# A change to a kernel

A Trainium2 kernel in Tile. Each change is traced through the code before it is run; then its result is given, and at the end why.

## The inputs

From the reference program:

~~~python
D_MODEL = 1024
BATCH = 1
SEQ = 1024
DEPTH = 2
CHUNK = 64
N_EVEN = (DEPTH + 1) // 2
N_ODD = DEPTH // 2
EPS = 1e-6
S5_WIDTH = D_MODEL
S5_GROUP = 16
S5_GROUPS = S5_WIDTH // S5_GROUP
S5_STATE = 64
RET_HEADS = 8
RET_DK = D_MODEL // (2 * RET_HEADS)
RET_DV = D_MODEL // RET_HEADS
RET_QK = RET_HEADS * RET_DK
RET_WIDTH = RET_HEADS * RET_DV
ROPE_BASE = 10000.0
AB_IN = 2 * S5_WIDTH + 2 * RET_QK + 2 * RET_WIDTH
AB_MIX = S5_WIDTH + RET_WIDTH
CONV_WIDTH = D_MODEL
CONV_K = 31
C_IN = 3 * CONV_WIDTH
kernel_name = 'hybrid_s5_retention_conformer_conv'
_drawn_inputs = setup_inputs
def setup_inputs(seed: int = 0) -> dict:
    key = jax.random.key(seed)
    ks = jax.random.split(key, 24)
    f32 = jnp.float32
    nrm = lambda k, shape, s: jax.random.normal(k, shape, f32) * s
    G, N, H = S5_GROUPS, S5_STATE, S5_GROUP
    a_re = -0.5 + nrm(ks[4], (N_EVEN, G, N), 0.01)
    a_im = math.pi * jnp.arange(N, dtype=f32)[None, None, :] + nrm(ks[5], (N_EVEN, G, N), 0.01)
    log_dt = jax.random.uniform(ks[6], (N_EVEN, G), f32, math.log(1e-3), math.log(1e-1))
    return {
        'x': nrm(ks[0], (BATCH, SEQ, D_MODEL), 1.0),
        'norm_g': 1.0 + nrm(ks[1], (DEPTH, D_MODEL), 0.01),
        'final_g': 1.0 + nrm(ks[2], (D_MODEL,), 0.01),
        'w_in_ab': nrm(ks[3], (N_EVEN, D_MODEL, AB_IN), D_MODEL ** -0.5),
        's5_a_re': a_re,
        's5_a_im': a_im,
        's5_log_dt': log_dt,
        's5_b_re': nrm(ks[7], (N_EVEN, G, N, H), (2.0 * H) ** -0.5),
        's5_b_im': nrm(ks[8], (N_EVEN, G, N, H), (2.0 * H) ** -0.5),
        's5_c_re': nrm(ks[9], (N_EVEN, G, H, N), (2.0 * N) ** -0.5),
        's5_c_im': nrm(ks[10], (N_EVEN, G, H, N), (2.0 * N) ** -0.5),
        's5_d': nrm(ks[11], (N_EVEN, S5_WIDTH), 1.0),
        's5_glu_w': nrm(ks[12], (N_EVEN, S5_WIDTH, S5_WIDTH), S5_WIDTH ** -0.5),
        's5_glu_b': nrm(ks[13], (N_EVEN, S5_WIDTH), 0.01),
        'w_out_ab': nrm(ks[14], (N_EVEN, AB_MIX, D_MODEL), AB_MIX ** -0.5),
        'w_in_c': nrm(ks[15], (N_ODD, D_MODEL, C_IN), D_MODEL ** -0.5),
        'conv_w': nrm(ks[16], (N_ODD, CONV_K, CONV_WIDTH), CONV_K ** -0.5),
        'conv_b': nrm(ks[17], (N_ODD, CONV_WIDTH), 0.01),
        'conv_ln_g': 1.0 + nrm(ks[18], (N_ODD, CONV_WIDTH), 0.01),
        'conv_ln_b': nrm(ks[19], (N_ODD, CONV_WIDTH), 0.01),
        'w_out_c': nrm(ks[20], (N_ODD, CONV_WIDTH, D_MODEL), CONV_WIDTH ** -0.5),
    }
def setup_inputs(seed=0):
    import zlib
    import numpy as np
    out = dict(_drawn_inputs(seed))
    spreads = {}
    factors = {'norm_g': 5.542,
     'final_g': 30.85,
     's5_a_re': 64.0,
     's5_a_im': 50.504,
     's5_log_dt': 51.168,
     's5_b_re': 64.0,
     's5_b_im': 64.0,
     's5_c_re': 64.0,
     's5_c_im': 64.0,
     's5_glu_b': 8.0,
     'conv_b': 8.0,
     'conv_ln_g': 49.534,
     'conv_ln_b': 47.93}
    for name, (base, spread) in spreads.items():
        noise = np.random.default_rng([zlib.crc32(name.encode()), seed]).standard_normal(out[name].shape)
        drawn = base * np.exp(spread * noise) if base else spread * noise
        out[name] = __import__('jax').numpy.asarray(drawn.astype(out[name].dtype))
    for name, factor in factors.items():
        out[name] = (out[name] * factor).astype(out[name].dtype)
    return out
~~~

## The kernel

This version passes the check below. Parts that the changes do not touch are left out, as marked.

~~~python
import math
from contextlib import ExitStack, nullcontext, contextmanager
from itertools import chain
import numpy as np
import concourse.bass as bass
import concourse.tile as tile
from concourse import mybir
from concourse.masks import make_identity
F32 = mybir.dt.float32
F32R = mybir.dt.float32r
I32 = mybir.dt.int32
AF = mybir.ActivationFunctionType
# ... lines 13 to 15 left out
P = 128
D = 1024
T = 1024
KB = 8
HALF = 512
NH = 8
EPS = 1e-6
CONV_K = 31
MAGIC = 12582912.0
N0, HOLD = 4, 2
WARM = 14
# ... lines 27 to 33 stand in the diff
LANES = 2
ORDER = (
# ... lines 36 to 48 left out
    ('SP', ('t_d', 2), ('wf_k1', 0)),
    ('Pool', ('cs2_1', 0), ('te7_1_0', 1)),
    ('Pool', ('s2q0_0', 1), ('cq_1', 5)),
    ('PE', ('mm_oc0_1_0', 6), ('mm_oc1_1_0', 8)),
# ... lines 53 to 70 stand in the diff
    ('Activation', ('gu2_1', 0), ('rs_7_0', 0)),
# ... lines 72 to 78 stand in the diff
    ('DVE', ('ysl1_0', 0), ('gu2_3', 0)),
    ('DVE', ('ysl3_0', 0), ('gu2_2', 0)),
)
def s5_order():
    seq = []
# ... lines 84 to 99 left out
def mv(ap):
    return ap.rearrange("p (a c) -> p c a", a=LANES)
def un(ap):
    return ap.rearrange("p (c a) -> p a c", a=LANES)
def nat(ap):
    return ap.rearrange("p (a c) -> p a c", a=LANES)
V_NG0, V_NG1, V_FG, V_GLUB, V_CB, V_LNG, V_LNB = range(7)
class Halves:
    def __init__(self, tiles):
        self.tiles = [t[:].rearrange("p (k n) -> p k n", k=KB // 2) for t in tiles]
    def __getitem__(self, i):
        p, kb, n = i
        return self.tiles[kb // (KB // 2)][p, kb % (KB // 2), n]
class Trunk:
    TAPS = (5, 5)
    def __init__(self, ctx, tc, A, out, dbg=None):
        self.ctx, self.tc, self.nc, self.A, self.out = ctx, tc, tc.nc, A, out
        self.dbg = dbg or {}
    def pool(self, name, bufs=1, space=None, stack=None, side=None):
        kw = {"space": space} if space is not None else {}
        if side is not None:
            kw["side"] = side
        if space is not DRAM:
            kw["reuse_waits"] = "tile"
        return (stack or self.ctx).enter_context(self.tc.tile_pool(name=name, bufs=bufs, **kw))
    def bank(self, name, aux=True):
        p = self.ps_aux if aux else self.ps_mm
        return p.tile([P, HALF], F32, name=name, tag="aux" if aux else "mm")
    def vec(self, which, kb):
        return self.vecs[:, which * KB + kb: which * KB + kb + 1]
    def plan(self):
# ... lines 131 to 145 stand in the diff
        seq += [(q, f"glu{i}") for i, q in enumerate(glu)]
        def wo(h):
            return [q for nb in range(8) for q in ((A["w_out"][nb], f"wos{nb}_{h}"),
                                                   (A["w_out"][8 + nb], f"wor{nb}_{h}"))]
# ... lines 150 to 160 left out
    def wnext(self, name, ahead=2):
        assert self.wseq[self.wgot][1] == name, (self.wseq[self.wgot][1], name)
        for i in range(self.wgot, min(self.wgot + ahead + 1, len(self.wseq))):
            if i not in self.wissued:
                self.wissued[i] = self.wload(*self.wseq[i])
        self.wgot += 1
        return self.wissued.pop(self.wgot - 1)
    def wahead(self, n):
        for i in range(self.wgot, self.wgot + n):
            if i not in self.wissued:
                self.wissued[i] = self.wload(*self.wseq[i])
# ... lines 172 to 175 left out
        tiles = None
        for tiles in self.wload_pieces(src, name, [D], [self.nc.vector if name[:2] in LO_V or name[:3] in LO_V else self.nc.gpsimd]):
# ... lines 178 to 184 left out
        wf = self.wp.tile([P, D], F32, name=f"wf_{name}", tag="wf", bufs=3)
        wh = self.wp.tile([P, KB, P], F32R, name=f"wh_{name}", tag="wh", bufs=3)
# ... lines 187 to 190 left out
            tiles = [self.op_tile(self.opA, "A1", f"wl{i}_{name}") for i in range(2)]
# ... lines 192 to 194 left out
        wl = self.wp.tile([P, KB, P], F32R, name=f"wl_{name}", tag="wl", bufs=3)
# ... lines 196 to 200 left out
        wf = self.wp.tile([P, D], F32, name=f"wf_{name}", tag="wf", bufs=3)
        wh = self.wp.tile([P, KB, P], F32R, name=f"wh_{name}", tag="wh", bufs=3)
        wl = self.wp.tile([P, KB, P], F32R, name=f"wl_{name}", tag="wl", bufs=3)
# ... lines 204 to 212 left out
    def mm3(self, ps, w, kb, x, start, stop, more=False):
        nc = self.nc
        wh, wl = w
        xh, xl = x
        xh, xl = mv(xh), mv(xl)
# ... lines 218 to 221 left out
    def gemm(self, ps, w, xs, hold=None):
        seq = [(w, xs, kb) for kb in range(KB)]
        self.gemm_seq(ps, seq, hold)
    def gemm_seq(self, ps, seq, hold=None):
# ... lines 226 to 230 left out
    def op_tile(self, pool, tag, name):
        return pool.tile([P, HALF], F32R, name=name, tag=tag)
    def run(self):
        tc, nc, A = self.tc, self.nc, self.A
        self.ps_mm = self.pool("ps_mm", 3, PSUM)
        self.cp = self.pool("cp")
        self.wp = self.pool("wp")
        self.opA = self.pool("opA", 16)
        self.dram = self.pool("dram", 1, DRAM)
        self.ident = self.cp.tile([P, P], F32, name="ident")
        make_identity(nc, self.ident)
        self.ones = self.cp.tile([P, P], F32, name="ones")
# ... lines 243 to 255 left out
        self.gs_d = dt("gs_d", [D, T])
        self.gr_d = dt("gr_d", [D, T])
        self.yn_d = dt("yn_d", [D, T])
# ... lines 259 to 264 stand in the diff
                self.layer0_front(st)
            with ExitStack() as st:
                self.ps_aux = self.pool("ps_aux", 5, PSUM, stack=st)
                self.retention(st)
        with ExitStack() as st:
            self.layer0_back_and_layer1(st)
        self.order(s5_order() + list(ORDER))
    def order(self, pairs):
# ... lines 273 to 279 left out
            key = i.engine.name, t.tensor.name.rsplit("_", 1)[0]
            n = seen[key] = seen.get(key, -1) + 1
            byname[(*key, n)] = i
        for engine, late, early in pairs:
            self.tc.add_manual_dep(byname[(engine, *late)], byname[(engine, *early)].name, mybir.DependencyInfo(
                mybir.DependencyClass.NoSync, mybir.DependencyReason.DATA), reason="order")
    def layer0_front(self, st):
        tc, nc, A = self.tc, self.nc, self.A
        sp = self.pool("s5c", 1, stack=st)
        uv = self.pool("uv", 1, stack=st)
        early, aux = ExitStack(), ExitStack()
        self.ps_aux = self.pool("ps_aux0", 5, PSUM, stack=aux)
        ev = self.pool("ev", 1, stack=early)
        xs = [[None] * KB for _ in range(2)]
# ... lines 294 to 308 left out
        for _ in range(WARM):
            nc.tensor.matmul(idle[:, :P], self.ones[:], self.ones[:], start=True, stop=True)
        acc = [self.bank(f"ss{h}") for h in range(2)]
        wp = [self.wload_pieces(*self.wseq[0], [256, 768], [nc.vector, nc.vector]),
              self.wload_pieces(*self.wseq[1], [D], [nc.gpsimd])]
        w2 = [next(w) for w in wp]
        self.wgot = 2
        xhs = []
        for kb in range(KB):
# ... lines 318 to 336 left out
        for kb in range(KB):
            with self.tc.issue_after(split.ins), self.tc.issue_after(xhs[min(2 * kb + 5, 2 * KB - 1)].ins):
                squares(kb)
        self.xs = xs
        u01 = [[self.bank(f"mm_u{nb}_{h}", aux=nb == 1 or h == 1) for h in range(2)] for nb in range(2)]
        for kb in range(KB):
# ... lines 343 to 350 left out
        self.Rtok = self.mid.tile([P, 8], F32, name="Rtok")
# ... lines 352 to 365 left out
        for kb in range(1, KB):
# ... lines 367 to 376 left out
            def evac(h, ps):
                r = self.R[:, h * HALF:(h + 1) * HALF]
                o = ut[:, ::-1, h * 64:(h + 1) * 64].rearrange("p j (a m) -> p j a m", a=LANES)
                with self.tc.issue_after(self.u_evac[0].ins) if nb == 1 else nullcontext():
                    self.u_evac[nb] = nc.vector.tensor_tensor(
                        o, ps[:].rearrange("p (m j a) -> p j a m", j=8, a=LANES),
                        r.rearrange("p (a m j) -> p j a m", j=8, a=LANES), op=ALU.mult)
# ... lines 384 to 389 left out
        def gate_block(nb, w, dst):
            gt = uv.tile([P, T], F32, name=f"gt_{nb}", tag="ut", bufs=2)
            def evac(h, ps):
                c = slice(h * HALF, (h + 1) * HALF)
                nc.vector.tensor_tensor(nat(gt[:, c]), un(ps[:]), nat(self.R[:, c]), op=ALU.mult)
                nc.scalar.activation(gt[:, c], gt[:, c], AF.Silu)
            scaled(nb, w, f"g{nb}", evac)
            k = nb % 8
            nc.scalar.dma_start(dst[k * P:(k + 1) * P], gt[:])
        for nb in range(3):
            u_block(nb)
        with self.tc.issue_after(xdma.ins), self.tc.issue_after(r_diag.ins):
            zero = ev.tile([P, P], F32, name="zero")
# ... lines 403 to 408 stand in the diff
        u_block(4)
        self.s5_turned(ev)
        early.close()
        self.s5 = self.pool("s5w", 1, stack=st)
        self.s5_first = self.s5_load(0)
        for nb in range(5, 8):
            u_block(nb)
# ... lines 416 to 421 stand in the diff
                self.s5_states(B)
                if B:
# ... lines 424 to 435 stand in the diff
                       bufs=1 if nb == 0 else 3)
# ... lines 437 to 439 left out
        elif nb < KB - 1:
# ... lines 441 to 445 left out
    def chained(self, made, last=None):
        for ins in made:
            if last is not None:
                self.tc.add_manual_dep(ins.ins, last.ins.name, mybir.DependencyInfo(
                    mybir.DependencyClass.NoSync, mybir.DependencyReason.DATA), reason="chained")
            last = ins
        return last
# ... lines 453 to 465 left out
    def rsqrt(self, dst, src, scale=1.0, pool=False):
# ... lines 467 to 474 left out
    def spread_split(self, ps, r4, pool, name, slots=(("dg", 1), ("sq", 1)), low_scalar=False):
        v, nb = self.nc.vector, r4.shape[1]
        parts = pool.tile([P, 2, nb], F32R, name=f"{name}_hl", tag="hl", bufs=2)
# ... lines 478 to 491 left out
    def spread(self, ps, r4, pool, name, tag="dg", bufs=1, more=()):
# ... lines 493 to 500 left out
    def wide_rsqrt(self, ps, pool, name, scale=1.0, table=None):
        nc, v = self.nc, self.nc.vector
        y, half = (pool.tile([P, HALF], F32, name=f"{name}_{tag}", tag=tag, bufs=1) for tag in ("dg", "sq"))
# ... lines 504 to 514 left out
        ps = self.bank(f"{name}_R")
# ... lines 516 to 518 left out
    def rstd(self, parts, pool, name, idle=0):
# ... lines 520 to 522 left out
        ps = self.bank(f"{name}_ps", aux=not idle)
        self.token_sums([(ps, a) for a in parts])
        if idle:
            wait = self.bank(f"{name}_wait", aux=False)
            with self.tc.issue_after(self.last_stat.ins):
                for _ in range(idle):
                    self.last_idle = nc.tensor.matmul(wait[:, :P], self.ones[:], self.ones[:], start=True, stop=True)
        r4 = pool.tile([P, 4], F32, name=f"{name}_r4", tag="r4", bufs=2)[:, :nb]
        self.rsqrt(r4, ps[:, 0:64 * nb].rearrange("p (b x) -> p b x", x=64)[:, :, 0], 1.0 / D)
        rp = self.bank(f"{name}_R", aux=not idle)
# ... lines 533 to 539 left out
    def s5_params(self, sp, tp):
        nc, A = self.nc, self.A
        v = nc.vector
        n_ = [0]
        NP = 32
        def t(shape=(NP,), dt=F32, keep=None):
            n_[0] += 1
            if keep:
                return sp.tile([P, *shape], dt, name=keep)
            return tp.tile([P, *shape], dt, name=f"s5t{n_[0]}", tag=f"s5t_{'x'.join(map(str, shape))}_{dt}",
                           bufs=4 if shape[0] in (3, 4, 8) else 8)
        def ts(o, a, s1, op0, s2=None, op1=None):
            if s2 is None:
                v.tensor_scalar(o[:], a, s1, None, op0=op0)
# ... lines 554 to 557 left out
            return eng.tensor_tensor(o, a, b, op=op)
        def load(name, shape, pool=sp):
            q = pool.tile([P, *shape], F32, name=f"s5_{name}")
            nc.sync.dma_start(q[:], A[name])
            return q
        prm = load("s5_prm", (3, NP))
        are, aim, ldt = prm[:, 0, :], prm[:, 1, :], prm[:, 2, :]
        br, bi = load("s5_br", (NP, 16), tp), load("s5_bi", (NP, 16), tp)
        self.cr, self.nci = load("s5_cr", (NP, 16)), load("s5_ci", (NP, 16))
        self.bd = [sp.tile([P, NP, 32], F32, name=f"s5_bd{c}") for c in "ri"]
        for q in self.bd:
            nc.gpsimd.memset(q[:], 0.0)
        self.dd = load("s5_dd", (8, 16))
        self.m01 = load("s5_m01", (P,))
        v.tensor_scalar(self.nci[:], self.nci[:], -1.0, None, op0=ALU.mult)
        def expf(x_ap, keep=None):
            x = t()
            ts(x, x_ap, -87.33, ALU.max, 88.37, ALU.min)
            k = t()
# ... lines 577 to 593 left out
        live = t()
# ... lines 595 to 643 left out
        def cmul(orr, oi, ar, ai, brr, bii, shape, eng=v):
# ... lines 645 to 662 left out
        self.r8 = t(keep="s5_r8")
# ... lines 664 to 717 left out
        x2 = [tp.tile([P, 2, NP, 16], F32, name=f"s5bb{i}", tag="sq", bufs=2) for i in range(2)]
        x1 = [x2[i // 2][:, i % 2] for i in range(4)]
        gp = nc.gpsimd
# ... lines 721 to 724 left out
        tt(self.bb[0][:], x1[0], x1[1], ALU.subtract, gp)
        tt(self.bb[1][:], x1[2], x1[3], ALU.add, gp)
    def big(self, name, tag, bufs):
        return self.s5.tile([P, 4, P], F32, name=name, tag=tag, bufs=bufs)
    def outer(self, B, o_r, o_i, ar, ai, br, bi, view, op_r=ALU.subtract, op_i=ALU.add):
# ... lines 730 to 736 stand in the diff
    def s5_bank(self, tag, B):
        return self.ps_s5.tile([P, HALF], F32, name=f"{tag}_{B}", tag=tag)
    def s5_turned(self, pool):
        nc = self.nc
        self.pt_d = self.dram.tile([2, 2, P, P], F32, name="pt_d")
        ps = self.bank("turn")
        for c in range(2):
# ... lines 744 to 750 stand in the diff
            for g in range(2):
                r = slice(64 * g, 64 * g + 64)
                with self.tc.issue_after(copied.ins):
                    nc.scalar.copy(q[r, :, 16 * g:16 * g + 16], t[r])
# ... lines 755 to 769 left out
        for bank, t in ((pr, ptr), (pi, pti)):
# ... lines 771 to 779 left out
    def s5_tables(self, B):
        nc, w = self.nc, self.s5
        gp, v = nc.gpsimd, nc.vector
# ... lines 783 to 787 left out
        vt = lambda ap: ap.rearrange("p q (a b) -> p q a b", b=16)
        ea = lambda t: t[:, 0:8, qs].rearrange("p a q -> p q a").unsqueeze(3).broadcast_to([P, 4, 8, 16])
        eb = lambda t: t[:, 0:16, qs].rearrange("p b q -> p q b").unsqueeze(2).broadcast_to([P, 4, 8, 16])
        made = [self.outer(B, Tc[:], Ts[:], ea(self.e2[0]), ea(self.e2[1]), eb(self.e1[0]), eb(self.e1[1]), vt)]
        W3 = w.tile([P, 2, 4, 9 * 16], F32, name=f"W3_{B}", tag="W3", bufs=2)
        made.append(self.outer(B, W3[:, 0], W3[:, 1], pj(self.pr), pj(self.pi), bj(self.cr), bj(self.nci), vm,
                           ALU.add, ALU.subtract))
        self.s5_last = self.chained(chain(*made), self.s5_last)
        R8 = self.big(f"R8_{B}", "R8", 1)
        for q in range(4):
            nc.scalar.mul(R8[:, q, :], self.m01[:], self.r8[:, 4 * B + q:4 * B + q + 1])
        self.s5_tab[B] = W3, Tc, Ts, R8, self.s5_w2(B)
    def s5_load(self, B):
        U = self.s5.tile([P, 8, P], F32, name=f"U_{B}", tag="U", bufs=2)
        with self.tc.issue_after(self.pt_load.ins) if B == 1 else nullcontext():
            self.u_load = self.nc.sync.dma_start(U[:], self.u_d[B].rearrange("j h g m -> (j h) g m"))
        return U
    def s5_states(self, B):
        nc, w = self.nc, self.s5
        gp, v = nc.gpsimd, nc.vector
        q0 = 4 * B
        W3, Tc, Ts, R8, W2 = self.s5_tab.pop(B)
        U = self.s5_load(B) if B else self.s5_first
        V = []
        for c in range(2):
            ps = self.s5_bank(f"v{c}", B)
            for q in range(4):
                for g2 in range(2):
                    r = slice(64 * g2, 64 * g2 + 64)
                    last_v = nc.tensor.matmul(ps[r, q * P:(q + 1) * P], W2[c][:, q, r], U[:, 2 * q + g2, :],
# ... lines 818 to 831 left out
    def s5_scan(self, B):
        nc, w = self.nc, self.s5
        v = nc.vector
        U, W3, V, Tc, Ts, R8, kp, Kg = self.s5_open.pop(B)
        kd = self.k_d[B]
        self.s5_turn = self.y_last
        for g in range(8):
            nc.sync.dma_start(bass.AP(tensor=kd.tensor, offset=kd.offset + 112 * P + 16 * g,
# ... lines 840 to 846 stand in the diff
        t2, t4 = (fl(self.big(f"m{i}_{B}", "tmpV", 4)) for i in range(2))
        v.tensor_tensor(t2, vi, ts, op=ALU.mult)
        v.tensor_tensor(t4, vr, ts, op=ALU.mult)
        v.tensor_tensor(vr, vr, tc, op=ALU.mult)
        v.tensor_tensor(vi, vi, tc, op=ALU.mult)
        v.tensor_tensor(vr, vr, t2, op=ALU.add)
        v.tensor_tensor(vi, vi, t4, op=ALU.subtract)
        for z in (vr, vi):
            v.tensor_tensor_scan(z, fl(R8), z, 0.0, op0=ALU.mult, op1=ALU.add)
        S = w.tile([P, 2, 4, P], F32, name=f"S_{B}", tag="S", bufs=1)
# ... lines 857 to 859 left out
        t2, t3 = (self.big(f"d{i}_{B}", "tmpV", 4) for i in range(2))
        v.tensor_tensor(c0(t2), c0(zi), c0(Ts), op=ALU.mult)
        v.tensor_tensor(c0(t3), c0(zr), c0(Ts), op=ALU.mult)
# ... lines 863 to 868 left out
    def s5_local(self, B):
        U, Wd, W3, S = self.s5_back[B]
# ... lines 871 to 874 left out
    def s5_out(self, B):
# ... lines 876 to 878 left out
        ps = [self.s5_bank(f"y{g2}", B) for g2 in range(2)]
# ... lines 880 to 891 left out
        last = self.chained(products(), self.kp_last if B < 7 else None)
        if B < 7:
            self.y_last = last
        for g2 in range(2):
# ... lines 896 to 901 stand in the diff
        for i, cb in enumerate((k, k + 4)):
# ... lines 903 to 911 stand in the diff
        (b11, b12), (b21, b22) = ((y[:, :HALF], y[:, HALF:]) for y in yns)
        v = nc.vector
        yield
        with self.tc.issue_after(self.last_raw.ins):
            v.tensor_tensor(b22, b22, b12, op=ALU.subtract)
# ... lines 917 to 921 left out
            hi = rp.tile([P, T], F32R, name=f"th{i}_{k}", tag="yp", bufs=1)
# ... lines 923 to 926 left out
    def glu_sums(self, g, tag):
# ... lines 928 to 934 left out
        with self.tc.issue_after(self.last_raw.ins):
            v.tensor_tensor(a22, a21, a22, op=ALU.add)
            v.tensor_tensor(a21, a11, a21, op=ALU.subtract)
            v.tensor_tensor(a11, a22, a11, op=ALU.subtract)
            v.tensor_tensor(a12, a12, a11, op=ALU.subtract)
        with self.tc.issue_after(self.last_swap.ins):
            for i in range(2):
                nc.sync.dma_start(self.ws_d[i, m, :, :, c].rearrange("p j k n -> p j (k n)"), q[i])
# ... lines 943 to 966 stand in the diff
                    nc.scalar.preload_act_table_set("gelu_apprx_tanh_and_others")
                parts = self.y_pass(rq, pair)
# ... lines 969 to 977 left out
            def turned():
# ... lines 979 to 982 left out
            if pair < 3:
                with self.tc.issue_after((self.ons[0] if pair in (1,) else self.masked[1]).ins):
                    if pair == 0:
                        self.glu_sums(2, "swp")
                    else:
                        next(parts, None)
    def ret_proj(self, pair):
# ... lines 990 to 997 stand in the diff
        def project(nm):
            w = self.wnext(f"{nm}{pair}")
            raw = raws[nm] = self.rq.tile([P, T], F32, name=f"{nm}raw_{pair}", tag="raw", bufs=2)
            for h in range(2):
                c = slice(h * HALF, (h + 1) * HALF)
# ... lines 1003 to 1006 left out
        def turn(nm, behind=None):
            raw, tab = raws[nm], tabs[nm]
            swp = self.rq.tile([P, T], F32, name=f"{nm}swp_{pair}", tag="swp", bufs=2)
# ... lines 1010 to 1013 left out
            cs = [slice(h * HALF, (h + 1) * HALF) for h in range(2)]
# ... lines 1015 to 1022 left out
        last = project("q")
# ... lines 1024 to 1027 left out
        if pair % 2 == 0:
            for add in qadds:
# ... lines 1030 to 1081 stand in the diff
            ps = self.bank(f"ktp{hf}_{pair}")
# ... lines 1083 to 1091 stand in the diff
        turned()
        S = rp.tile([P, 8, P], F32, name=f"S_{pair}", tag="S", bufs=1)
        for hf in range(2):
            ps = self.bank(f"kv{hf}_{pair}")
# ... lines 1096 to 1115 left out
        for hf in range(2):
# ... lines 1117 to 1129 left out
        for hh in range(2):
# ... lines 1131 to 1134 left out
        todo = []
        for hf in range(2):
# ... lines 1137 to 1161 left out
                on = rp.tile([P, 4, P], F32, name=f"on_{h}_{hf}", tag="on", bufs=3)
# ... lines 1163 to 1174 left out
        for hh in range(2):
# ... lines 1176 to 1181 left out
    def layer0_back_and_layer1(self, st):
        nc, A = self.nc, self.A
        v, gp = nc.vector, nc.gpsimd
        lp = self.lp
        opB = self.pool("opB", 16, stack=st)
        self.ps_aux = self.pool("ps_aux1", 1, PSUM, stack=st)
# ... lines 1188 to 1195 left out
                        f2 = self.wp.tile([P, 2, HALF], F32, name=f"{name}f{i}", tag="wf", bufs=3)
                    f = f2[:, i % 2, :]
                else:
                    f = lp.tile([P, HALF], F32, name=f"{name}f{i}", tag="tp", bufs=3)[:]
                nc.sync.dma_start(f, part)
                a, b = (self.op_tile(self.opA, f"A{h}", f"{name}{q}{i}") for q in "hl")
# ... lines 1202 to 1206 left out
        B = lambda j, h: [self.yn_d[rows(4 * j + k), hs(h)] for k in range(4)]
# ... lines 1208 to 1210 left out
                ops = [self.op_tile(self.opA, f"A{h}", f"{name}{q}{k}") for q in "hl"]
# ... lines 1212 to 1215 left out
        b11, b21 = load_split(B(0, 0), "y11", 0, True), load_split(B(1, 0), "y21", 0, True, self.last_kt)
# ... lines 1217 to 1221 left out
        def product(ps, w, a, x, more=False):
            for k in range(4):
                self.mm3(ps[:], w, 4 * a + k, (x[k][0][:], x[k][1][:]), k == 0 and not more, k == 3, more)
        def spare(name, n):
            return ps_cv.tile([P, HALF], F32, name=name, tag=("cv", "cn")[n % 2])
        held, zs_ = [], {}
        def gated(nb, h, z, turned=False):
# ... lines 1229 to 1244 left out
                a, b = (self.op_tile(opB, f"B{h}", f"ys{q}{nb}_{h}") for q in "hl")
# ... lines 1246 to 1265 left out
        t4 = load_sum("yt4", 1, 0, 0)
        for i, x in ((6, t2), (7, t3), (4, t4)):
            for m in range(2):
# ... lines 1269 to 1273 left out
                for a in range(2):
# ... lines 1275 to 1281 left out
                    else:
                        total = v.tensor_tensor((u2 if i == 6 else u3)[n][:], u2[n][:], ps[:], op=ALU.add)
# ... lines 1284 to 1331 left out
                a, b = (self.op_tile(self.opA, f"A{h}", f"h1{q}{kb}_{h}") for q in "hl")
# ... lines 1333 to 1385 left out
                    s0 = lp.tile([P, HALF], F32, name=f"tp{nb}_{h}_0", tag="tp", bufs=3)
# ... lines 1387 to 1389 left out
                        sk = lp.tile([P, HALF], F32, name=f"tp{nb}_{h}_{k}", tag="tp", bufs=3)
# ... lines 1391 to 1403 left out
                    e0 = lp.tile([P, HALF], F32, name=f"te{nb}_{h}_0", tag="tp", bufs=3)
                    nc.scalar.mul(e0[:], u[:, NT[h]:NT[h] + HALF], cw[:, nb, NT[h]:NT[h] + 1])
                    for k in range(NT[h] + 1, NT[h] + more):
                        ek = lp.tile([P, HALF], F32, name=f"te{nb}_{h}_{k}", tag="tp", bufs=3)
# ... lines 1408 to 1431 left out
            sm = lp.tile([P, HALF], F32, name=f"cs_{h}", tag="cs", bufs=1)
# ... lines 1433 to 1441 left out
        def csquare(h, nb, bank=None):
            sq = bank or (self.opA.tile([P, HALF], F32, name=f"cvq{nb}_{h}", tag="A1") if h else
                  lp.tile([P, HALF], F32, name=f"cvq{nb}_{h}", tag="sq", bufs=1))
# ... lines 1445 to 1688 left out
def _shape_constants():
    f = np.float32
    c = {}
    half = 32
# ... lines 1693 to 1697 left out
    gam = 1.0 - 2.0 ** (-5.0 - np.arange(NH, dtype=np.float64))
    i = np.arange(P, dtype=np.float64)
    qd = 0.125 * gam[:, None] ** ((np.arange(T) % P)[None, :] + 1.0)
    qdec = np.repeat(qd.reshape(4, 2, 1, T), 64, axis=2).reshape(4, P, 1, T)
    c["rope_q"] = (rope[None] * qdec).astype(f)
    jj, ii = np.meshgrid(i, i, indexing="ij")
# ... lines 1704 to 1710 stand in the diff
    c["s5_m01"] = m01
    return {k: np.ascontiguousarray(v) for k, v in c.items()}
def layout(inp):
    inp = {k: np.asarray(v) for k, v in inp.items()}
    f = np.float32
    A = {}
    A["xT"] = inp["x"][0].T.reshape(KB, P, T)
    w = inp["w_in_ab"][0]
    s5p = np.arange(D).reshape(8, 8, 16).transpose(0, 2, 1).reshape(D)
    order = np.concatenate([w[:, 0:1024][:, s5p], w[:, 1024:2048][:, s5p], w[:, 4096:5120], w[:, 2048:3072]],
# ... lines 1721 to 1729 stand in the diff
    A["w_out"] = np.concatenate([_blocks(wo[:1024][s5p]), _blocks(wo[1024:])], 0)
    A["w_c"] = _blocks(inp["w_in_c"][0])
    A["w_out_c"] = _blocks(inp["w_out_c"][0])
    col = lambda v: v.reshape(KB, P).T
    A["vecs"] = np.concatenate([col(inp["norm_g"][0]), col(inp["norm_g"][1]), col(inp["final_g"]),
# ... lines 1735 to 1766 left out
~~~

## The check

Each version is built for the chip and then run in the instruction-level simulator with its race detector on. The run must end, and the outputs must be finite and agree with the reference within bounds. A version can fail by a data race, a semaphore race, a deadlock, NaN or inf, wrong values, a read of memory that it has not written, or a refusal by the build. The simulator fills memory that was never written with NaN and refuses most reads of bytes that still belong to an earlier tile. Tile gives a tile its slot at its first write; tiles of one tag take their slots in the order in which the code first writes them, while other ready work may be reordered; a deadlock over slots is found when the kernel is built.

## Change 1, to the kernel above

~~~diff
--- before.py
+++ after.py
@@ -27,7 +27,7 @@
 RMM = 5
 IDLE = 4
 TWICE = ("wo", "cb", "ca", "cg")
-LO_V = {f"g{i}" for i in range(1, 10)} | {"u4", "u5", "u6", "wos", "wor"}
+LO_V = {"va", "vb", "vc", "vd", "ve", "vf", "vg", "vh", "vi", "vj", "vk", "vl"} | {f"g{i}" for i in range(1, 10)} | {"u4", "u5", "u6", "wos", "wor"}
 NORM_TAP = 23, 11
 G0 = 3
 MORE = {(1, 6): 4}
@@ -53,18 +53,12 @@
     ('DVE', ('ss0', 0), ('xl_7_1', 0)),
     ('DVE', ('ss1', 0), ('xl_7_1', 0)),
     ('Activation', ('wh_glu3', 0), ('sg0_0', 0)),
-    ('Pool', ('qswp_0', 0), ('wl_v0_0_3', 0)),
-    ('Pool', ('qswp_0', 1), ('wl_v0_0_3', 0)),
-    ('Activation', ('yn_4', 0), ('wh_v0_0_2', 0)),
-    ('SP', ('gs1_0', 0), ('wf_v0_1_2', 0)),
-    ('Activation', ('y21h0', 0), ('v_3', 6)),
     ('Pool', ('yg6_1', 0), ('wl_glu13', 0)),
     ('DVE', ('y22l2', 0), ('gu3_2', 0)),
     ('Pool', ('yg5_1', 0), ('wl_glu12', 0)),
     ('PE', ('mm_wo0_0', 42), ('mm_wo1_0', 8)),
     ('Activation', ('y22h3', 0), ('mm_gluy0', 0)),
     ('DVE', ('y22l3', 0), ('mm_gluy1', 0)),
-    ('Activation', ('yn_2', 0), ('v_2', 4)),
     ('PE', ('mm_g8_1', 18), ('kp_0', 7)),
     ('PE', ('mm_g9_0', 0), ('kp_0', 7)),
     ('Activation', ('wh_glu2', 0), ('rs_6_0', 0)),
@@ -72,7 +66,6 @@
     ('DVE', ('kraw_3', 0), ('sc0_2', 1)),
     ('DVE', ('kraw_3', 0), ('sc1_2', 1)),
     ('DVE', ('yn_6', 1), ('sc1_2', 1)),
-    ('Activation', ('y11h2', 0), ('v_3', 5)),
     ('DVE', ('th1_3', 0), ('y11l3', 0)),
     ('SP', ('t_d', 14), ('y21f2', 1)),
     ('Activation', ('wh_glu7', 0), ('ysh3_0', 0)),
@@ -131,15 +124,22 @@
         A = self.A
         seq = [(A["w_u01"][nb] if nb < 2 else A["w_ab"][nb], f"u{nb}") for nb in range(8)]
         seq += [(A["w_ab"][nb], f"g{nb}") for nb in range(8, 24)]
+        quads = lambda w: lambda i, j, m: w[i, m, :, j]
+        summed = lambda d: lambda n, m: d[n // 2, m, :, n % 2]
+        self.wv_d = self.dram.tile([2, 2, P, 2, KB, P], F32, name="wv_d")
+        quad, sums = quads(A["w_v"]), summed(self.wv_d)
+        val = [q for f in (lambda m: quad(0, 0, m), lambda m: quad(0, 1, m), lambda m: sums(0, m), lambda m: sums(2, m),
+                           lambda m: quad(1, 1, m), lambda m: sums(3, m), lambda m: sums(1, m)) for q in (f(0), f(1))]
+        val = [(q, f"v{chr(97 + i)}") for i, q in enumerate(val)]
         for p in range(4):
-            seq += [(A["w_ab"][28 + p], f"k{p}"), (A["w_ab"][24 + p], f"q{p}")]
+            k, q = (A["w_ab"][28 + p], f"k{p}"), (A["w_ab"][24 + p], f"q{p}")
+            seq += [k, q]
             if p == 0:
-                seq += [(A["w_v"][j], f"v{p}_{h}_{j}") for h in range(2) for j in range(4)]
-            elif p > 1:
-                seq += [(A["w_v"][2 * p + i], f"v{p}_{i}") for i in range(2)]
+                seq += val[:12]
+            elif p == 2:
+                seq[-1:] = [*val[12:], q]
         self.ws_d = self.dram.tile([2, 2, P, 2, KB, P], F32, name="ws_d")
-        quad = lambda i, j, m: A["w_glu"][i, m, :, j]
-        sums = lambda n, m: self.ws_d[n // 2, m, :, n % 2]
+        quad, sums = quads(A["w_glu"]), summed(self.ws_d)
         glu = [q for m in range(2) for q in (quad(0, 0, m), quad(0, 1, m))]
         glu += [q(m) for q in (lambda m: sums(0, m), lambda m: sums(2, m), lambda m: quad(1, 1, m)) for m in range(2)]
         glu += [sums(n, m) for m in range(2) for n in (3, 1)]
@@ -259,6 +259,7 @@
         self.yr_d = dt("yr_d", [D, T])
         self.t_d = dt("t_d", [2, 2, HALF, T])
         self.x1_d = dt("x1_d", [D, T])
+        self.tx_d = dt("tx_d", [KB, P, T])
         with ExitStack() as mid:
             self.mid = self.pool("mid", 1, stack=mid)
             with ExitStack() as st:
@@ -403,6 +404,7 @@
             nc.gpsimd.memset(zero[:], 0.0)
             nc.sync.dma_start(self.k_d[:, :112].rearrange("b r c -> r b c"),
                               zero[:112].unsqueeze(1).broadcast_to([112, 8, P]))
+            self.turn_pool = sp
             self.s5_params(sp, ev)
         self.s5_tab, self.s5_back, self.s5_open, self.s5_last = {}, {}, {}, None
         u_block(3)
@@ -416,6 +418,7 @@
         aux.close()
         self.ps_s5 = self.pool("ps_s5", 1, PSUM, stack=st)
         self.s5_tables(0)
+        self.sums_open = []
         for nb in range(8, 24):
             B = (nb - 8) // 2
             if nb % 2 == 0:
@@ -424,12 +427,14 @@
                     self.s5_out(B - 1)
                 self.s5_scan(B)
                 self.s5_local(B)
+                self.sums_step(B)
             w = self.wnext(f"g{nb}")
             with self.tc.issue_after(self.s5_turn.ins) if nb % 2 == 0 and B else nullcontext():
                 gate_block(nb, w, self.gs_d if nb < 16 else self.gr_d)
             if nb % 2 and B < 7:
                 self.s5_tables(B + 1)
         self.s5_out(7)
+        self.sums_step(8)
     def square_sum(self, pool, t, nb, h, key, accs, bank=None):
         nc = self.nc
         sq = bank() if bank else pool.tile([P, HALF], F32, name=f"{key}q{nb}_{h}", tag="sacc" if nb == 0 else "ev",
@@ -730,7 +735,7 @@
         gp = self.nc.gpsimd
         for o, op, (a0, b0), (a1, b1) in ((o_r, op_r, (ar, br), (ai, bi)), (o_i, op_i, (ar, bi), (ai, br))):
             n = o.shape[2]
-            t = self.s5.tile([P, 4, 9 * 16], F32, name=f"o_{B}", tag="tmpP", bufs=2)[:, :, :n]
+            t = self.s5.tile([P, 4, 9 * 16], F32, name=f"o_{B}", tag="tmpP", bufs=1)[:, :, :n]
             yield gp.tensor_tensor(view(t), a1, b1, op=ALU.mult)
             yield gp.tensor_tensor(view(o), a0, b0, op=ALU.mult)
             yield gp.tensor_tensor(o, o, t, op=op)
@@ -744,7 +749,7 @@
             for a in range(2):
                 nc.tensor.transpose(ps[:, (2 * c + a) * P:(2 * c + a + 1) * P],
                                     self.pc[c][:, 4 * a:4 * a + 4, :].rearrange("p a b -> p (a b)"), self.ident[:])
-        t = self.mid.tile([P, 4, P], F32, name="turned")
+        t = self.turn_pool.tile([P, 4, P], F32, name="turned")
         copied = nc.scalar.copy(t[:].rearrange("p q n -> p (q n)"), ps[:])
         nc.scalar.dma_start(self.pt_d[:].rearrange("c a r n -> r (c a) n"), t[:])
         for q, t in zip(self.bd, self.bb):
@@ -840,7 +845,7 @@
                                       ap=[[P, 16], [16 * P, 8], [1, 16]]),
                               Kg[16 * g:16 * g + 16].rearrange("p (j o) -> p j o", j=8))
         Wd = w.tile([P, 8, P], F32, name=f"Wd_{B}", tag="Wd", bufs=1)
-        nc.sync.dma_start(Wd[:], bass.AP(tensor=kd.tensor, offset=kd.offset, ap=[[P, P], [16 * P, 8], [1, P]]))
+        self.wd_load = nc.sync.dma_start(Wd[:], bass.AP(tensor=kd.tensor, offset=kd.offset, ap=[[P, P], [16 * P, 8], [1, P]]))
         fl = lambda t: t[:].rearrange("p q n -> p (q n)")
         tc, ts = fl(Tc), fl(Ts)
         vr, vi = V[0][:], V[1][:]
@@ -896,6 +901,50 @@
             self.yb_copy = nc.scalar.copy(yb[:].rearrange("p (q g) m -> p q g m", g=2)[:, :, g2, :],
                            ps[g2][:].rearrange("p (q m) -> p q m", q=4))
         nc.scalar.dma_start(self.y_d[B].rearrange("i h g m -> (i h) g m"), yb[:])
+    def sums_step(self, B):
+        nc, gp = self.nc, self.nc.gpsimd
+        stores = []
+        for dst, b in self.sums_open:
+            (b11, b12), (b21, b22) = ((t[:] for t in q) for q in b)
+            x = dst[0] == "x"
+            made = [lambda: gp.tensor_tensor(b22, b22, b12, op=ALU.subtract),
+                    lambda: gp.tensor_tensor(b12, b12, b11, op=ALU.subtract),
+                    lambda: gp.tensor_tensor(b11, b22, b11, op=ALU.add),
+                    lambda: gp.tensor_tensor(b21, b21, b11, op=ALU.subtract)] if x else [
+                    lambda: gp.tensor_tensor(b22, b21, b22, op=ALU.add),
+                    lambda: gp.tensor_tensor(b21, b11, b21, op=ALU.subtract),
+                    lambda: gp.tensor_tensor(b11, b22, b11, op=ALU.subtract),
+                    lambda: gp.tensor_tensor(b12, b12, b11, op=ALU.subtract)]
+            self.s5_last = self.chained((f() for f in made), self.s5_last)
+            stores.append((dst, b))
+        todo = {2: ("x0",), 3: ("x1",), 4: ("x2",), 5: ("x3",), 6: ("w0", "w1"), 7: ("w2", "w3")}.get(B, ())
+        self.sums_open = []
+        def place(name, i, h, load):
+            g = int(name[1])
+            half = slice(h * HALF, (h + 1) * HALF)
+            if name[0] == "x":
+                return (self.A["xT"] if load else self.tx_d)[g + 4 * i, :, half]
+            w = self.A["w_v"] if load else self.wv_d
+            return w[i, g // 2, :, h, g % 2 * 4:g % 2 * 4 + 4].rearrange("p k n -> p (k n)")
+        def store():
+            for name, b in stores:
+                for i in range(2):
+                    for h in range(2):
+                        nc.sync.dma_start(place(name, i, h, False), b[i][h][:])
+            stores.clear()
+        with self.tc.issue_after(self.wd_load.ins):
+            if not todo:
+                store()
+            for name in todo:
+                b = [[None] * 2 for _ in range(2)]
+                for n, (i, h) in enumerate(((0, 0), (0, 1), (1, 0), (1, 1))):
+                    if n == 3:
+                        store()
+                    t = b[i][h] = self.s5.tile([P, HALF], F32, name=f"sm{name}{i}{h}", tag="sm", bufs=7)
+                    nc.sync.dma_start(t[:], place(name, i, h, True))
+                    if name[0] == "x":
+                        nc.scalar.mul(t[:], t[:], self.vec(V_NG0, int(name[1]) + 4 * i))
+                self.sums_open.append((name, b))
     def y_pass(self, rp, k):
         nc = self.nc
         yns = []
@@ -903,9 +952,8 @@
             yt = rp.tile([P, 8, P], F32, name=f"yp_{cb}", tag="yp", bufs=1)
             nc.sync.dma_start(yt[:], self.y_d[cb].rearrange("i h g m -> (h g) i m"))
             yn = rp.tile([P, P, 8], F32, name=f"yn_{cb}", tag="ynt", bufs=2)
-            with self.tc.issue_after((self.last_v if i else self.third_v).ins) if k == 2 else nullcontext():
-                for m in ((slice(0, 64), slice(64, P)) if k in (1, 2, 3) else (slice(0, P),)):
-                    nc.scalar.activation(yn[:, m], yt[:, :, m].rearrange("p i m -> p m i"), AF.Gelu_apprx_tanh)
+            for m in ((slice(0, 64), slice(64, P)) if k in (1, 2, 3) else (slice(0, P),)):
+                nc.scalar.activation(yn[:, m], yt[:, :, m].rearrange("p i m -> p m i"), AF.Gelu_apprx_tanh)
             yn = yn[:].rearrange("p m i -> p (m i)")
             nc.sync.dma_start(self.yn_d[cb * P:(cb + 1) * P], yn)
             yns.append(yn)
@@ -943,24 +991,28 @@
     def retention(self, st):
         nc, A = self.nc, self.A
         rp = self.rp = self.pool("ret", 1, stack=st)
-        early = ExitStack()
+        early, made = ExitStack(), ExitStack()
         rq = self.rq = self.pool("retq", 1, stack=early, side="right")
+        vw = self.pool("retv", 1, stack=made)
         self.rk = rq.tile([P, 2, T], F32, name="ropek")
         nc.sync.dma_start(self.rk[:], A["rope_k"])
         self.g128 = rp.tile([P, 4], F32, name="g128")
         nc.sync.dma_start(self.g128[:], A["ret_g128"])
+        self.kdec = rp.tile([P, NH], F32, name="kdec")
+        nc.sync.dma_start(self.kdec[:], A["ret_kdec"])
         ahead = None
         for pair in range(4):
             cur = list(ahead or self.ret_proj(pair))[-1]
             ahead = pair == 1 and self.ret_proj(pair + 1)
             if ahead:
                 next(ahead)
-            for g, tag in (((0, "swp"), (1, "raw")), (), ((3, "raw"),), ())[pair]:
+                self.ret_values_last()
+            for g, tag in (((0, "swp"), (1, "swp")), (), ((3, "raw"),), ())[pair]:
                 self.glu_sums(g, tag)
             if pair == 0:
-                V = self.ret_values_wide()
-            elif pair > 1:
-                V = self.ret_values(pair)
+                V = self.ret_values(vw)
+                made.close()
+                self.rb = self.pool("retb", 1, stack=st)
             with ExitStack() as held:
                 if pair:
                     held.enter_context(self.tc.issue_after(self.last_rs.ins))
@@ -990,8 +1042,7 @@
         nc, A, rp = self.nc, self.A, self.rp
         mask = rp.tile([P, 2, P], F32, name=f"retmask_{pair}", tag="retmask", bufs=2)
         nc.sync.dma_start(mask[:], A["ret_mask"][:, 2 * pair:2 * pair + 2])
-        kdec = rp.tile([P, 2, 64], F32, name=f"kdec_{pair}", tag="kdec", bufs=2)
-        nc.sync.dma_start(kdec[:], A["ret_kdec"][:, 2 * pair:2 * pair + 2])
+        kdec = self.kdec[:, 2 * pair:2 * pair + 2]
         tq = self.rq.tile([P, 2, T], F32, name=f"ropeq_{pair}", tag="ropeq", bufs=1)
         nc.sync.dma_start(tq[:], A["rope_q"][pair])
         raws, tabs = {}, {"k": self.rk, "q": tq}
@@ -1030,52 +1081,71 @@
                 add()
             qadds = ()
         yield krot, qrot, qadds, mask, kdec
-    def ret_values(self, pair):
+    def ret_values(self, vw):
+        nc, v = self.nc, self.nc.vector
+        V = {(i, h): self.rp.tile([P, 4, HALF], F32, name=f"v_{i}{h}", tag="v", bufs=4) for i in range(2) for h in range(2)}
+        us = [self.bank(f"mm_v{b}") for b in range(4)]
+        cs = lambda h: slice(h * HALF, (h + 1) * HALF)
+        xq = lambda k0, h: self.xs[h][k0:k0 + 4]
+        def sums(name, k0, h):
+            res = []
+            for i in range(2):
+                f = self.rq.tile([P, 2, HALF], F32, name=f"{name}f{i}", tag="raw", bufs=2)
+                nc.sync.dma_start(f[:], self.tx_d[k0 + 2 * i:k0 + 2 * i + 2, :, cs(h)].rearrange("k p t -> p k t"))
+                for k in range(2):
+                    a, b = (self.op_tile(vw, "t", f"{name}{q}{2 * i + k}") for q in "hl")
+                    nc.scalar.copy(a[:], f[:, k])
+                    nc.gpsimd.tensor_tensor(b[:], f[:, k], a[:].bitcast(F32), op=ALU.subtract)
+                    res.append((a, b))
+            return res
+        def evac(i, h, of):
+            for b in range(4):
+                nc.scalar.mul(nat(V[i, h][:, b, :]), un(us[b][:]), self.Rtok[:, 4 * of + b:4 * of + b + 1])
+        def added(i, h, us=us):
+            for b in range(4):
+                o = nat(V[i, h][:, b, :])
+                v.scalar_tensor_tensor(o, un(us[b][:]), self.Rtok[:, 4 * h + b:4 * h + b + 1], o, op0=ALU.mult, op1=ALU.add)
+        self.v_added, self.v_got = added, 0
+        product = lambda x, fresh: self.ret_product(us, x, fresh)
+        t2 = sums("xt2", 0, 0)
+        product(xq(0, 0), True)
+        for b in range(4):
+            nc.scalar.copy(V[1, 1][:, b, :], us[b][:])
+        product(xq(4, 0), False)
+        for b in range(4):
+            nc.scalar.mul(nat(V[0, 0][:, b, :]), un(us[b][:]), self.Rtok[:, b:b + 1])
+            nc.scalar.copy(us[b][:], V[1, 1][:, b, :])
+        t3 = sums("xt3", 4, 1)
+        product(t2, False)
+        evac(0, 1, 1)
+        t4 = sums("xt4", 4, 0)
+        product(t3, False)
+        evac(1, 1, 1)
+        t1 = sums("xt1", 0, 1)
+        product(t4, False)
+        evac(1, 0, 0)
+        product(t1, True)
+        added(1, 1)
+        added(0, 1)
+        return lambda p, b, hh: V[p < 2, b // 4][:, b % 4, (2 * (p % 2) + hh) * P:(2 * (p % 2) + hh + 1) * P]
+    def ret_values_last(self):
+        us = [self.bank(f"mm_w{b}") for b in range(4)]
+        self.ret_product(us, self.xs[1][4:], True)
+        self.v_added(0, 1, us)
+    def ret_product(self, us, x, fresh):
         nc = self.nc
-        wv = [self.wnext(f"v{pair}_{i}") for i in range(2)]
-        vt = self.rp.tile([P, 8, 256], F32, name=f"v_{pair}", tag="v", bufs=2)
-        for b in range(8):
-            ps = self.bank(f"mm_v{pair}_{b}", aux=False)
-            h, o = b // 4, (b % 4) * P
-            for kb in range(KB):
-                xh, xl = self.xs[h][kb]
-                i, k4 = kb // 4, kb % 4
-                wh = wv[i][0][:].rearrange("p (k a) n -> p k (a n)", a=2)[:, k4, :]
-                wl = wv[i][1][:].rearrange("p (k a) n -> p k (a n)", a=2)[:, k4, :]
-                wh, wl = mv(wh), mv(wl)
-                nc.tensor.matmul(ps[:, :256], xh[:, o:o + P], wh, start=kb == 0, stop=False)
-                nc.tensor.matmul(ps[:, :256], xh[:, o:o + P], wl, start=False, stop=False)
-                nc.tensor.matmul(ps[:, :256], xl[:, o:o + P], wh, start=False, stop=kb == KB - 1)
-            self.last_v = nc.scalar.mul(nat(vt[:, b, :]), un(ps[:, :256]), self.Rtok[:, b:b + 1])
-            if b == 2:
-                self.third_v = self.last_v
-        return lambda p, b, hh: vt[:, b, hh * P:(hh + 1) * P]
-    def ret_values_wide(self):
-        nc = self.nc
-        res = []
-        for h in range(2):
-            vt = self.rp.tile([P, 4, HALF], F32, name=f"v_0_{h}", tag="v", bufs=2)
-            pss = [self.bank(f"mm_v0_{h}_{b}") for b in range(4)]
-            for j in range(4):
-                wh, wl = (t[:].rearrange("p (k a) n -> p k (a n)", a=4)
-                          for t in self.wnext(f"v0_{h}_{j}", 1 if h and j == 3 else 2))
-                for b in range(4):
-                    o = slice(b * P, (b + 1) * P)
-                    for k in range(2):
-                        kb = 2 * j + k
-                        xh, xl = self.xs[h][kb]
-                        wk, wj = mv(wh[:, k, :]), mv(wl[:, k, :])
-                        nc.tensor.matmul(pss[b][:], xh[:, o], wk, start=kb == 0, stop=False)
-                        nc.tensor.matmul(pss[b][:], xh[:, o], wj, start=False, stop=False)
-                        nc.tensor.matmul(pss[b][:], xl[:, o], wk, start=False, stop=kb == KB - 1)
+        for m in range(2):
+            wh, wl = (t[:].rearrange("p (k a) n -> p k (a n)", a=4) for t in self.wnext(f"v{chr(97 + self.v_got)}"))
+            self.v_got += 1
             for b in range(4):
-                last = nc.scalar.mul(nat(vt[:, b, :]), un(pss[b][:]), self.Rtok[:, 4 * h + b:4 * h + b + 1])
-            res.append(vt)
-        with self.tc.issue_after(last.ins):
-            self.wahead(2)
-        return lambda p, b, hh: res[b // 4][:, b % 4, (2 * p + hh) * P:(2 * p + hh + 1) * P]
+                o = slice(b * P, (b + 1) * P)
+                for k in range(2 * m, 2 * m + 2):
+                    (xh, xl), wk, wj = x[k], mv(wh[:, k % 2, :]), mv(wl[:, k % 2, :])
+                    for n, (l, r) in enumerate(((xh, wk), (xh, wj), (xl, wk))):
+                        nc.tensor.matmul(us[b][:], l[:, o], r, start=fresh and k == n == 0, stop=k == 3 and n == 2,
+                                         **({} if fresh else {"skip_group_check": True}))
     def ret_heads(self, pair, K, Q, qadds, mask, kdec, V, turned, scored):
-        nc, rp = self.nc, self.rp
+        nc, rp = self.nc, self.rb
         v = nc.vector
         kt = rp.tile([P, 8, P], F32, name=f"kt_{pair}", tag="kt", bufs=1)
         for hf in range(2):
@@ -1083,9 +1153,9 @@
             for b in range(4):
                 t0 = (4 * hf + b) * P
                 nc.tensor.transpose(ps[:, b * P:(b + 1) * P], K[:, t0:t0 + P], self.ident[:])
-            kd = kdec[:].rearrange("p h d -> p (h d)")
-            self.last_kt = v.tensor_tensor(kt[:, 4 * hf:4 * hf + 4, :], ps[:].rearrange("p (b d) -> p b d", b=4),
-                                           kd.unsqueeze(1).broadcast_to([P, 4, P]), op=ALU.mult)
+            heads = lambda ap: ap.rearrange("p b (h d) -> p b h d", h=2)
+            self.last_kt = v.tensor_tensor(heads(kt[:, 4 * hf:4 * hf + 4, :]), ps[:].rearrange("p (b h d) -> p b h d", b=4, h=2),
+                                           kdec.unsqueeze(1).unsqueeze(3).broadcast_to([P, 4, 2, 64]), op=ALU.mult)
         with self.tc.issue_after(self.last_kt.ins):
             for add in qadds:
                 add()
@@ -1704,7 +1774,7 @@
     ok = ~((ii < 64) & (jj >= 64))
     m = np.where(ok[:, None, :], gam[None, :, None] ** (np.abs(ii - jj) - (ii + 1.0))[:, None, :], 0.0)
     c["ret_mask"] = m.astype(f)
-    c["ret_kdec"] = np.repeat((gam[None, :] ** (127.0 - i)[:, None])[:, :, None], 64, axis=2).astype(f)
+    c["ret_kdec"] = (gam[None, :] ** (127.0 - i)[:, None]).astype(f)
     c["ret_g128"] = np.repeat((gam ** 128.0).reshape(4, 2).T, 64, axis=0).astype(f)
     m01 = np.ones((P, P), f)
     m01[:, 0] = 0.0
@@ -1721,9 +1791,8 @@
                            axis=1)
     A["w_ab"] = _blocks(order)
     A["w_u01"] = np.ascontiguousarray(A["w_ab"][:2].reshape(2, P, 2, 4, P).transpose(2, 1, 3, 0, 4)).reshape(2, P, KB, P)
-    wv = w[:, 3072:4096].reshape(2, 4, P, 4, 256)
-    A["w_v"] = wv.transpose(3, 0, 2, 1, 4).reshape(8, P, KB, P)
-    A["w_v"][:4] = w[:, 3072:3584].reshape(4, 2, P, HALF).transpose(0, 2, 1, 3).reshape(4, P, KB, P)
+    wv = np.roll(w[:, 3072:4096], HALF, axis=1).reshape(2, 2, 2, P, 2, HALF)
+    A["w_v"] = np.ascontiguousarray(wv.transpose(4, 1, 3, 0, 2, 5)).reshape(2, 2, P, 2, KB, P)
     wg = inp["s5_glu_w"][0][s5p][:, s5p].reshape(2, 4, P, 2, 2, 2, P)
     A["w_glu"] = np.ascontiguousarray(wg.transpose(3, 4, 2, 0, 5, 1, 6)).reshape(2, 2, P, 2, KB, P)
     wo = inp["w_out_ab"][0]
~~~

### Trace

1. The diff, in order.
- `LO_V` gains `va`..`vl`; several ORDER pairs naming `v0_*`, `v_2`, `v_3` go.
- `plan`: `wv_d` in DRAM; 14 value pieces `va`..`vn`, twelve after `q0`, two between `k2` and `q2`.
- `tx_d` in DRAM.
- `turned` moves from `mid` to `sp`; tag `tmpP` goes from 2 slots to 1; `wd_load` is kept.
- `sums_step(B)` for B = 0..8: tag `sm` in `s5`, 7 slots of [P,512].
- `y_pass` loses one `issue_after`.
- `retention`: pools `retv` and `retb`; `kdec` becomes [P,8], loaded once; glu sum 1 uses tag `swp`.
- `ret_values`, `ret_values_last` and `ret_product` replace both old value functions; tag `v` has 4 slots, banks `us` are 4 aux tiles, tag `t` is in `retv`.
- `kt` multiplies by broadcast `kdec`; `w_v` and `ret_kdec` host layouts change.

2. Weight layout. `np.roll(..., HALF, axis=1)` puts old columns 512..1023 into half 0. The reshape and transpose give [n half, m, p, k half, kk, 512]. `quads` takes `w[i, m, :, j]`, which is [P,8,128]. `ret_product` views it as two rows of 512 and uses `wh[:, k % 2, :]` for k = 2m, 2m+1, so the k block is 4j+2m+kk. The reader `V[p < 2, ...]` sends pairs 0 and 1 to half 1, the old first half. These agree.

3. Is the algebra right? With x as B (b11 = k half 0, token half 0), `sums_step` leaves b22 = B22-B12, b12 = B12-B11, b11 = B22-B12+B11, b21 = B21-b11. For weights: b22 = A21+A22, b21 = A11-A21, b11 = A21+A22-A11, b12 = A12-b11. `summed` maps n = 0,1,2,3 to b11, b12, b21, b22. The products then run: A11·B11, saved raw in `V[1, 1]`; plus A12·B21 gives C11. P1 is restored and S2·T2 gives U2; S3·T3 gives U3; A22 times the negated T4 gives C21. Fresh S1·T1 is added to both remaining blocks, and S4·B22 is added later to `V[0, 1]`. That is the Winograd form, each token half with its own `Rtok` columns.

4. Restoring P1 through ScalarE and then accumulating with `start=False`: does it add? The PSUM page of the Trainium skill says ScalarE writes leave the written-bits alone, and the first product's `start=True` matmul set them over all 512 columns. The later matmul therefore accumulates onto the restored data.

5. Slots of `sm`: x0 takes tiles 1..4. At B=3, x1 takes 5,6,7, then `store()` frees x0, then tile 8. At B=6, w0 takes 17..20 and w1 takes 21..24. Before the B=7 stores, w0 and w1 make eight live tiles in seven slots. Is that a cycle? Tile 24 waits for one of w0's tiles, whose Pool ops and stores in step 7 come earlier in `sums_open` than w1's and do not read w1. Work on w0 can go ahead and free the slot. Tiles 29..32 repeat this with w2's stores in step 8. No cycle follows from the printed lines.

6. DRAM hand-over: `wv_d` stores end in `sums_step(8)`. The load of `ve`, the first piece from `wv_d`, is issued from `wnext` at `vc`, later in code. `tx_d` is written by step 6 and read in `ret_values`. Both precede their readers, and Tile tracks the tiles; the definition of `dt` is left out.

7. `tmpP` with one slot: in `outer`, t is written, read by `o, o, t`, then the next t is written, all on a Pool chain in that same order. The single slot delays only.

8. `kdec`: host [128,8], slice `[:, 2*pair:2*pair+2]`, `unsqueeze(1).unsqueeze(3)` to [P,1,2,1], broadcast to [P,4,2,64], against views (b h d). Shapes match.

9. Slots of tag `t`. The pool is `vw = self.pool("retv", 1, stack=made)`, and `pool(self, name, bufs=1, ...)` passes `bufs=1`. The tiles come from `self.op_tile(vw, "t", ...)`, and `op_tile` is `pool.tile([P, HALF], F32R, name=name, tag=tag)` with no `bufs` of its own. By contrast `opA` is opened with 16. So tag `t` has one slot of 2 KiB per partition. How many must live together? In `sums("xt2", 0, 0)`, the first trip i=0, k=0 makes a = `xt2h0` and b = `xt2l0`. `nc.scalar.copy(a[:], f[:, k])` is the first write of a and takes the slot. `nc.gpsimd.tensor_tensor(b[:], f[:, k], a[:].bitcast(F32), ...)` is the first write of b and needs a slot under the same tag.

10. Can a be released first? Its readers are that very subtract, and the matmuls in `product(t2, False)` through `res.append((a, b))`. The subtract cannot start until b has a slot; b has none until a is released; a is not released until the subtract and the matmuls are done. The matmuls also read b. The later trips (`h1`, `l1` to `h3`, `l3`) would add more: eight tiles are live per call, and `t3` is made before the product of `t2`, for up to sixteen. Reordering other ready work does not break this wait.

11. Could the tag get slots elsewhere? `op_tile` appears whole and unchanged, and `pool` maps its second argument straight to `bufs`. Nothing printed overrides it.

12. Remaining places. `made.close()` before `retb` opens hands memory over between pools, after every value read of `t` in code. `ret_values_last` wants `vm` right after the first `next(ahead)`; the yield's place is left out. Tag `raw` with two slots holds f for i=0 and i=1, which release after their splits. None of these comes before step 9 as a certainty.

13. Forecast: algebra, layouts and DRAM ordering close, but the one-slot tag `t` forms a wait cycle at the first split in `ret_values`, on every schedule. It should be met when the kernel is built, as a slot deadlock.

Verdict before the run: it deadlocks (chance of passing: 4 in 100).

### Result

The version deadlocked.

~~~text
DeadlockException: Deadlock detected!
Tile retmask_2_4367 (needed by I-4368, InstDMACopy from kernel.py::1044) is waiting for a slot of tag 'retmask' of pool 'ret' (bufs=2); all of that tag's slots are held by retmask_0_3340, retmask_1_4223.
Tile xt3f0_3666 (needed by I-3667, InstDMACopy from kernel.py::1094) is waiting for a slot of tag 'raw' of pool 'retq' (bufs=2); all of that tag's slots are held by xt2f0_3514, xt2f1_3524.
Tile xt2l0_3517 (needed by I-3519, InstTensorTensor from kernel.py::1098) is waiting for a slot of tag 't' of pool 'retv' (bufs=1); all of that tag's slots are held by xt2h0_3516.
Tile ropeq_2_4369 (needed by I-4370, InstDMACopy from kernel.py::1047) is waiting for a slot of tag 'ropeq' of pool 'retq' (bufs=1); all of that tag's slots are held by ropeq_1_4225.
Tile ktp1_0_4021 (needed by I-4022, InstMatmult from kernel.py::1155) is waiting for a slot of tag 'aux' of pool 'ps_aux' (bufs=5); all of that tag's slots are held by ktp0_0_4015, mm_v0_3510, mm_v1_3511, mm_v2_3512, mm_v3_3513.
Tile wh_vh_3717 (needed by I-3720, InstTensorCopy from kernel.py::210) is waiting for a slot of tag 'wh' of pool 'wp' (bufs=3); all of that tag's slots are held by wh_ve_3599, wh_vf_3629, wh_vg_3687.
Tile wf_vk_3854 (needed by I-3857, InstDMACopy from kernel.py::208) is waiting for a slot of tag 'wf' of pool 'wp' (bufs=3); all of that tag's slots are held by wf_vh_3716, wf_vi_3770, wf_vj_3800.
Tile yt2h0_5496 (needed by I-5498, InstDMACopy from kernel.py::1283) is waiting for a slot of tag 'A1' of pool 'opA' (bufs=16); all of that tag's slots are held by xh_0_1_146, xh_1_1_159, xh_2_1_169, xh_3_1_182, xh_4_1_192, xh_5_1_202, xh_6_1_212, xh_7_1_222, xl_0_1_147, xl_1_1_160, xl_2_1_170, xl_3_1_183, xl_4_1_193, xl_5_1_203, xl_6_1_213, xl_7_1_223.
Tile yp_1_4499 (needed by I-4500, InstDMACopy from kernel.py::953) is waiting for a slot of tag 'yp' of pool 'retq' (bufs=1); all of that tag's slots are held by th1_0_4009.
[cut]
~~~

## Trying a fix

Steps 9 and 10 found it. Tag `t` of `retv` has bufs=1; `xt2h0_3516` holds the slot while I-3519 needs `xt2l0_3517`. The repair must hold the eight tiles of one `sums` call, because `t2` is split before the first product. The message is cut.

~~~diff
--- before.py
+++ after.py
@@ -994,5 +994,5 @@
         early, made = ExitStack(), ExitStack()
         rq = self.rq = self.pool("retq", 1, stack=early, side="right")
-        vw = self.pool("retv", 1, stack=made)
+        vw = self.pool("retv", 8, stack=made)
         self.rk = rq.tile([P, 2, T], F32, name="ropek")
         nc.sync.dma_start(self.rk[:], A["rope_k"])
~~~

Eight slots take all of `t2`. The splits of `t3` then wait only for `product(t2, False)`, whose weights `ve` and `vf` are requested earlier, and `t4` and `t1` follow alike. The new cost is 16 KiB instead of 2 KiB per partition in `retv`, given back at `made.close()` before `retb` opens; sixteen slots would take 32 KiB without need. The SBUF total rests partly on left-out lines, and a second fault may be hidden, but passing is likely. Chance of passing: 88 in 100.

The patched version passed the check.

The run confirms that eight slots end the deadlock; the patched version was not run on a chip. The patch cures the fault, keeps the change, and gives up splitting `t3` ahead of the matmuls of `product(t2, False)`. "must hold the eight tiles" is unproven: with m=0 the product reads `x[0]` and `x[1]` alone. "wait only for" is false: `t3` also needs `raw` slots. The build found room for the 16 KiB, which the printed lines alone could not show.

## Why change 1 failed

In Tile the `bufs` of a pool is the slot count of each tag that sets none of its own, and a slot returns only after the last use of its tile. An instruction that reads one tile and first writes another of the same tag therefore needs two slots. The rule is Tile's, not the chip's. Before the change the value products read `self.xs` directly and split no sums of the inputs into tiles of a new tag.

On a chip. The build stops while the instructions are being ordered, so no program exists and nothing reaches a chip.

The trace in hindsight. The forecast was right, and by the real cause; steps 9 and 10 decided it and hold. The patched version passed, so the doubts that the first run left open are settled for the check: the seven-slot `sm` of step 5, the DRAM hand-over of step 6, which rested on the left-out `dt`, and step 12's doubt about `ret_values_last`, which rested on the left-out yield. None of them hid a second fault.

To carry over. When a change moves operand tiles to a new pool through a helper that sets no `bufs`, count the tiles of that tag that one instruction and the later products need together, and compare with the pool's `bufs`.
